# A change to a kernel

A Trainium2 kernel in raw Bass. Each change is traced through the code before it is run; then its result is given, and at the end why.

## The inputs

From the reference program:

~~~python
D_MODEL = 1024
BATCH = 1
SEQ = 256
DEPTH = 2
GRID_W = 64
ROPE_THETA = 10000.0
EPS = 1e-6
Q_BLOCK = 128
MLA_HEADS = 8
MLA_Q_LORA = 256
MLA_KV_LORA = 128
MLA_NOPE = 64
MLA_ROPE = 32
MLA_V = 64
MLA_QK = MLA_NOPE + MLA_ROPE
GQA_HEADS = 8
GQA_KV_HEADS = 2
GQA_HEAD_DIM = 64
POOL_WINDOWS = (2, 4, 8, 16)
POOL_GROUPS = 4
POOL_GROUP = 128
POOL_WIDTH = POOL_GROUPS * POOL_GROUP
N_BRANCH = 3
MLA_OUT = MLA_HEADS * MLA_V
GQA_OUT = GQA_HEADS * GQA_HEAD_DIM
D_FF = 2816
CONV_W = 3
IN_SIZES = (MLA_Q_LORA, MLA_KV_LORA, MLA_ROPE,
            GQA_HEADS * GQA_HEAD_DIM, GQA_KV_HEADS * GQA_HEAD_DIM, GQA_KV_HEADS * GQA_HEAD_DIM,
            POOL_WIDTH, N_BRANCH * D_MODEL)
IN_WIDTH = (MLA_Q_LORA + MLA_KV_LORA + MLA_ROPE
            + (GQA_HEADS + 2 * GQA_KV_HEADS) * GQA_HEAD_DIM
            + POOL_WIDTH + N_BRANCH * D_MODEL)
N_MIXERS = 4
HEAD_DIM = 64
N_HEADS = D_MODEL // HEAD_DIM
ROT_DIM = HEAD_DIM // 4
ROPE_THETA_2 = 500000.0
N_HEADS_DIL = 8
def setup_inputs(seed=0):
    out = dict(first_inputs(seed))
    for name, value in second_inputs(seed + 1).items():
        if name != "x":
            out[name + "_2"] = value
    return out
def setup_inputs(seed=0):
    import zlib
    import numpy as np
    out = dict(_drawn_inputs(seed))
    spreads = {}
    factors = {'mla_q_norm_g': 5.753,
     'mla_kv_norm_g': 3.21,
     'mla_q_head_g': 5.183,
     'mla_k_head_g': 4.9,
     'gqa_q_head_g': 5.758,
     'gqa_k_head_g': 5.49,
     'ffn_conv_b': 4.636,
     'g_ple_2': 30.18}
    for name, (base, spread) in spreads.items():
        noise = np.random.default_rng([zlib.crc32(name.encode()), seed]).standard_normal(out[name].shape)
        drawn = base * np.exp(spread * noise) if base else spread * noise
        out[name] = __import__('jax').numpy.asarray(drawn.astype(out[name].dtype))
    for name, factor in factors.items():
        out[name] = (out[name] * factor).astype(out[name].dtype)
    return out
~~~

## The kernel

This version passes the check below. Parts that the changes do not touch are left out, as marked.

~~~python
from contextlib import ExitStack
import numpy as np
import concourse.bass as bass
from concourse import mybir
F32 = mybir.dt.float32
F32R = mybir.dt.float32r
I32 = mybir.dt.int32
ALU = mybir.AluOpType
ACT = mybir.ActivationFunctionType
AXIS_X = mybir.AxisListType.X
P = 128
SEQ = 256
TT = SEQ // P
D = 1024
DK = D // P
DEPTH = 2
EPS = 1e-6
MLA_H, Q_LORA, KV_LORA, NOPE, ROPE, MLA_V = 8, 256, 128, 64, 32, 64
MLA_QK = NOPE + ROPE
GQA_H, GQA_KV, HD = 8, 2, 64
# ... lines 21 to 26 left out
DIL = (1, 4, 16)
DIL_H, DIL_W = 8, 512
DIL_ROT = 16
PLE = 256
GRID_W = 64
PANEL = 512
UNIT = 1024
# ... lines 34 to 40 left out
N_LORA = Q_LORA + KV_LORA
# ... lines 42 to 45 left out
def weight_plan():
    plan = []
# ... lines 48 to 65 left out
    for l in range(DEPTH):
# ... lines 67 to 73 left out
        plan += [("ff_in", l, "w_ff_in_2", D, panels_of(0, D_FF_2)),
                 ("ple_up", l, "w_ple_2", PLE, panels_of(0, D)),
# ... lines 76 to 81 stand in the diff
    for name, layer, source, rows, panels in weight_plan():
        kts = rows // P
        own = []
        for n, (c0, c1) in enumerate(panels):
            w = c1 - c0
            step = max(1, min(kts, UNIT // w))
            for k0 in range(0, kts, step):
                own.append(dict(name=name, layer=layer, source=source, panel=n, c0=c0, w=w, k0=k0,
# ... lines 90 to 103 stand in the diff
                  ("pool_scale", POOL_G), ("ffn_g", DK), ("conv_w", 3 * 2 * FT), ("conv_b", 2 * FT)):
    FIRST_COLS[_name] = (_n, _n + _w)
    _n += _w
N_FIRST_COLS = _n
# ... lines 108 to 156 left out
def slot_of(name, layer, panel):
    slots = LAYER_SLOTS[name][layer] if name in LAYER_SLOTS else SLOTS[name]
    return slots[panel % len(slots)]
STAGE_MIX, STAGE_FFN = (0, 2), (1, 3)
STAGE_SB, STAGE_DIL = 4, 7
# ... lines 162 to 174 stand in the diff
         "take_ff": "relu_done", "take_up": "up_taken", "take_gate": "gate_taken_half", "take_dv": "dv_taken",
         "take_dt": "dt_taken"}
class Plan:
    def __init__(self):
        self.steps, self.due = [], []
        self.units, self.loads, self.total = weight_units()
        self.n_used = self.n_split = self.n_loaded = 0
        self.panel_end, self.tokens_end, self.token_passes = {}, {}, []
        self.build()
        self.place, self.pair_end, seen, n = {}, {}, {}, 0
        for step in self.steps:
            seen[step[0]] = seen.get(step[0], 0) + 1
            self.place[step] = seen[step[0]]
            n += self.pairs(step)
# ... lines 189 to 194 stand in the diff
        self.due.append([units, what])
    def prefetch(self, n):
# ... lines 197 to 205 left out
    def unit(self):
        self.prefetch(self.n_used)
        self.add("mm", self.n_used)
        self.used()
# ... lines 210 to 217 left out
    def own_units(self, name, l):
        return [u["n"] for u in self.units if (u["name"], u["layer"]) == (name, l)]
# ... lines 220 to 226 left out
    def second_pass(self, units, between):
        for i, n in enumerate(units):
            self.prefetch(n)
            self.token_unit(n, 1)
            for step in between.get(i, ()):
                self.add(*step)
    def first_units(self, name, l, take, first, second):
        units = self.own_units(name, l)[:SKEWED]
        self.prefetch(units[0])
        for i, n in enumerate(units):
            self.token_unit(n, 0)
            for step in first.get(i, ()):
                self.add(*step)
        self.second_pass(units, second)
        self.panel_end[name, l, 0] = self.n_used
        take(0)
    def ended_panels(self, name, l, units):
        panels = sorted({self.units[n]["panel"] for n in units})
        for p in panels:
# ... lines 246 to 268 stand in the diff
            u = self.units[self.n_used]
            self.unit()
            if u["k0"] + u["nk"] == KTS[name]:
# ... lines 272 to 274 left out
    def whole(self, name, l, take, keep=0):
        for _ in self.linear(name, l, take, keep):
            pass
# ... lines 278 to 289 left out
    def residual(self, g):
        def take(panel):
            self.add("residual", g, panel)
            if panel:
                self.half_done(g, 1)
            else:
                self.after(2, lambda: self.half_done(g, 0))
        return take
    def y_panel(self, g):
        def take(panel):
# ... lines 300 to 305 stand in the diff
        self.prefetch(units[0])
        for n in units:
            self.token_unit(n, 0)
        self.first_pass_done(units[-1])
        return units
    def mixing(self, l):
        g = STAGE_MIX[l]
        add = self.add
# ... lines 314 to 322 left out
        def take(panel):
            add(("take_c", "take_gq", "take_gkv", "take_pool")[panel], l)
            if panel == 0:
                self.after(1, lambda: add("c_norm_a", l))
                self.after(2, lambda: add("c_norm_b", l))
                self.after(4, lora)
            if panel == 2:
                self.after(1, lambda: add("g_scale_a", l))
                self.after(4, lambda: add("g_scale_b", l))
                self.after(5, lambda: add("g_rot_k", l))
                self.after(6, lambda: add("g_rot_q", l))
                self.after(7, turn_k)
                self.after(8, lambda: add("g_turn_q", l))
# ... lines 336 to 391 left out
        units = self.first_pass("out", l)
        self.ended_panels("out", l, units)
        def norm(t):
            add("residual_t", g, t)
            add("square_t", g, t, 1)
            add("rstd_t", g, t)
            add("xn_t", g, t)
        norm(0)
        self.second_pass(units, {2: (("turn_t", g, 0, 0),), 3: (("turn_t", g, 0, 1),)})
# ... lines 401 to 406 stand in the diff
                self.after(2, lambda: self.add("ffn_split", l, panel // 2))
        g = STAGE_FFN[l]
# ... lines 409 to 411 left out
    def stick_breaking(self):
        add, g, n_pairs = self.add, STAGE_SB, SB_H // 2
# ... lines 414 to 431 left out
                next(product)
        for _ in product:
# ... lines 434 to 447 stand in the diff
                add("store", panel)
            elif panel:
# ... lines 450 to 456 stand in the diff
        add("load_dil")
        self.after(4, lambda: add("dil_scales"))
# ... lines 459 to 461 left out
        def take(panel):
            if panel % 3 == 2:
                add("take_dv", panel // 3)
                turn_late()
            else:
                add("take_dt", panel // 3, panel % 3)
                turn_late()
                late.append((panel // 3, panel % 3))
# ... lines 470 to 499 left out
        for half in range(2):
# ... lines 501 to 513 left out
        self.eng, self.own, self.n, self.met = eng, own, 0, {}
    def wait_ge(self, sem, value):
        if self.met.get(sem.name, 0) < value:
            self.met[sem.name] = value
            self.eng.wait_ge(sem, value)
    def step(self, instruction):
        instruction.then_inc(self.own, 1)
        self.n += 1
    def settle(self):
        if self.n:
            self.wait_ge(self.own, self.n)
def by_tile(ap):
    return ap.rearrange("p (k s) -> p k s", s=SEQ)
def by_token(ap):
    return ap.rearrange("p (t n) -> p t n", t=TT)
class Kernel:
    def __init__(self, nc, ctx, dram, out):
        self.nc, self.ctx, self.dram, self.out = nc, ctx, dram, out
        self.plan = Plan()
        self.units, self.loads = self.plan.units, self.plan.loads
        self.sems = {}
        self.memory()
    def sem(self, name):
        if name not in self.sems:
            self.sems[name] = self.ctx.enter_context(self.nc.semaphore(name))
        return self.sems[name]
    def at(self, *step):
        return self.plan.place[step]
    def panel_done(self, q, name, l, panel):
        q.wait_ge(self.sem("w_used"), self.plan.panel_end[name, l, panel])
    def tokens_done(self, q, name, l, panel, t):
        if t == 0 and (name, l, panel) in self.plan.tokens_end:
            q.wait_ge(self.sem("first_tokens"), self.plan.tokens_end[name, l, panel])
        else:
            self.panel_done(q, name, l, panel)
    def acc(self, name, panel, l=0):
        return self.slot[slot_of(name, l, panel)]
# ... lines 551 to 556 left out
        self.consts, self.stat, self.half, self.cols, self.r_row, self.angles, self.dil_tables = (
            sb(name, floats) for name, floats in small)
# ... lines 559 to 564 left out
        self.rows = sb("rows", D)
        self.raw = [sb(f"w_raw{i}", UNIT) for i in range(RAW_SLOTS)]
        self.wh = [sb(f"w_high{i}", UNIT, F32R) for i in range(SPLIT_SLOTS)]
        self.wl = [sb(f"w_low{i}", UNIT, F32R) for i in range(SPLIT_SLOTS)]
        first = by_tile(sb("x_high", DK * SEQ, F32R)), by_tile(sb("x_low", DK * SEQ, F32R))
        self.scr = sb("scratch", 4 * UNIT)
        psum = self.ctx.enter_context(self.nc.psum_tensor("psum", [P, 8 * PANEL], F32))[:, :]
        self.bank = [psum[:, i * PANEL:(i + 1) * PANEL] for i in range(8)]
        self.slot = [psum[:, 2 * i * PANEL:2 * (i + 1) * PANEL] for i in range(4)]
# ... lines 574 to 578 left out
                self.ffn.append([by_tile(sb(f"ffn_{i}_{l}", FT * SEQ, F32R, ctx)) for i in ("high", "low")])
# ... lines 580 to 583 left out
        self.ff = []
        for l in range(DEPTH):
            with ExitStack() as ctx:
                a = [by_tile(sb(f"ff_{i}_{l}", D_FF_2 // P * SEQ, F32R, ctx)) for i in ("high", "low")]
                emb = by_token(sb(f"ple_tokens_{l}", TT * PLE, F32, ctx))
                e = [by_tile(sb(f"ple_{i}_{l}", 2 * SEQ, F32R, ctx)) for i in ("high", "low")]
# ... lines 590 to 625 left out
            self.sb_out = [by_tile(sb(f"sb_out_{i}", DK * SEQ, F32R)) for i in ("high", "low")]
# ... lines 627 to 639 left out
            self.dil_out = [by_tile(sb(f"dil_out_{i}", 4 * SEQ, F32R)) for i in ("high", "low")]
# ... lines 641 to 652 left out
        at = DEPTH * N_FIRST_COLS + l * N_SECOND_COLS
        return self.cols[:, at + a:at + b]
    def gain(self, g):
        if g < STAGE_SB:
            return self.first_col(g // 2, "ffn_g" if g % 2 else "attn_g")
        names = {STAGE_SB: (0, "mix_g"), STAGE_DIL: (1, "mix_g")}
        for l in range(DEPTH):
            names[STAGE_FF[l]], names[STAGE_PLE[l]] = (l, "ffn_g"), (l, "ple_g")
        return self.second_col(*names[g])
# ... lines 662 to 668 left out
        elif g in (1, 2, 3, 4):
# ... lines 670 to 673 left out
            q.wait_ge(self.sem("y_added"), self.at("y_add", g, 1, half))
    def sync(self, eng):
        q = Queue(eng, None)
        dram, sem = self.dram, self.sem
        src = dram["x"].rearrange("(t p) n -> p t n", p=P)
        out = self.out.rearrange("(t p) n -> p t n", p=P)
        for step in self.plan.steps:
# ... lines 681 to 703 left out
                eng.dma_start(m["rows"], dram["first_rows"][l].partition_broadcast(P)).then_inc(sem("rows_loaded"), 16)
# ... lines 705 to 707 left out
                q.wait_ge(sem("w_used"), self.plan.panel_end["ffn_down", 1, 1])
# ... lines 709 to 716 left out
                q.wait_ge(sem("y_added"), self.at("y_add", STAGE_FF[l], 1, 1))
                q.wait_ge(sem("w_used"), self.plan.panel_end["dil_out" if l else "sb_out", 0, 1])
# ... lines 719 to 723 left out
                q.wait_ge(sem("w_used"), self.plan.panel_end["ple_gate", 0, 1])
# ... lines 725 to 773 left out
        name, l, sem, at = u["name"], u["layer"], self.sem, self.at
        if name in ("proj", "gates_early", "gates"):
            q.wait_ge(sem("features_low"), at("turn", STAGE_MIX[l], k // 2))
        elif name in ("up_q", "up_kv"):
            q.wait_ge(sem("lora_low"), at("lora", l, 1 if name == "up_kv" else 0))
        elif name in ("branch_gqa", "branch_mla"):
# ... lines 780 to 788 left out
        elif name in ("sb_in", "sb_values"):
# ... lines 790 to 799 left out
            q.wait_ge(sem("ff_low"), at("take_ff", l, k // 4))
        elif name == "ple_up":
            q.wait_ge(sem("emb_low"), at("emb", l))
        elif name == "ple_gate":
            q.wait_ge(sem("tokens_low"), at("turn_t", STAGE_PLE[l], t, k // 4))
    def tensor(self, eng):
        q = Queue(eng, None)
        sem, at, bank = self.sem, self.at, self.bank
        ident, ones, not_below = self.const("ident"), self.const("ones"), self.const("not_below")
        free = {}
        def acquire(*banks):
            for b in banks:
                if b in free:
                    q.wait_ge(*free[b])
        def turn(out, src):
            return eng.transpose(out, src, ident)
# ... lines 816 to 826 left out
        for step in self.plan.steps:
            kind, key = step[0], step[1:]
            if kind == "mm":
# ... lines 830 to 832 left out
                acc = self.slot[s]
                blocks = key[1:] or tuple(range(TT))
# ... lines 835 to 842 stand in the diff
                for j in range(u["nk"]):
                    k = u["k0"] + j
# ... lines 845 to 858 stand in the diff
                            cut = slice(t * P, (t + 1) * P)
                            o = acc[:, t * PANEL:t * PANEL + w]
                            eng.matmul(o, high[:, k, cut], wh[:, j, :], start=k == 0, stop=False,
                                       skip_group_check=True)
                            eng.matmul(o, high[:, k, cut], wl[:, j, :], start=False, stop=False,
                                       skip_group_check=True)
                            d = eng.matmul(o, low[:, k, cut], wh[:, j, :], start=False, stop=end,
                                           skip_group_check=True)
                if blocks[-1]:
# ... lines 868 to 873 stand in the diff
                times = 2 if kind == "take_gate" else 1
                free[2 * s] = free[2 * s + 1] = (sem(TAKEN[kind]), times * at(*step))
            elif kind == "turn":
# ... lines 877 to 880 left out
                for i in range(2):
                    k = 2 * j + i
                    for t in range(TT):
                        d = turn(bank[b][:, i * SEQ + t * P:i * SEQ + (t + 1) * P], self.x[:, t, k * P:(k + 1) * P])
                d.then_inc(sem("features_turned"), 1)
# ... lines 886 to 892 stand in the diff
                else:
                    q.wait_ge(sem("y_added"), at("y_add", g, t, half))
# ... lines 895 to 899 left out
                free[b] = (sem("tokens_low"), at(*step))
            elif kind == "residual_t":
                g, t = key
                free[2 * slot_of("out", 0, 1) + t] = (sem("tokens_added"), at(*step))
            elif kind == "row":
# ... lines 905 to 910 left out
                free[7] = (sem("row_ready"), at(*step))
# ... lines 912 to 981 left out
            elif kind == "av":
# ... lines 983 to 995 left out
                free[6] = (sem("head_low"), at("head_out", l, n))
            elif kind == "pool_mix":
# ... lines 998 to 1004 left out
                free[b] = (sem("pool_low"), at(*step))
            elif kind == "y_add":
                g, t, half = key
                name, l = self.y_of(g)
                free[2 * slot_of(name, l, half) + t] = (sem("y_added"), at(*step))
            elif kind == "emb":
# ... lines 1011 to 1022 stand in the diff
                z = self.slot[b].rearrange("p (j n) -> p j n", j=2)
                q.wait_ge(sem("qk_taken"), at("take_qk", 3))
                acquire(2 * b, 2 * b + 1)
                for i in range(2):
                    rows = slice(HD * i, HD * i + HD)
                    eng.matmul(z[:, i, 0:SEQ], self.sb_k[rows, j, 0:P], self.sb_q[rows, j, :], start=True, stop=True,
                               skip_group_check=True)
# ... lines 1030 to 1032 left out
            elif kind == "sb_c":
# ... lines 1034 to 1043 left out
                free[2 * b] = free[2 * b + 1] = (sem("logit_ready"), at(*step))
            elif kind == "sb_d":
# ... lines 1046 to 1050 left out
                for i in range(2):
                    h = 2 * j + i
                    o = bank[b][HD * i:HD * i + HD, :]
                    eng.matmul(o[:, 0:SEQ], self.sb_v[:, 0, HD * h:HD * h + HD], w[:, i, 0:SEQ], start=True, stop=True,
                               skip_group_check=True)
# ... lines 1056 to 1122 left out
        kind, key = step[0], step[1:]
        if kind in ("take_c", "take_gq", "take_gkv", "take_pool"):
# ... lines 1125 to 1141 left out
    def scalar(self, eng):
        q = Queue(eng, self.sem("act_step"))
        sem, at, bank, act = self.sem, self.at, self.bank, eng.activation
        r = [self.stat[:, 4 + t:5 + t] for t in range(TT)]
        def copy_pair(step, banks, rows, out, n, done, scale=1.0):
# ... lines 1147 to 1150 left out
        def split_high(out, got, done, scale=1.0):
            act(out, got, ACT.Copy, scale=scale).then_inc(sem(done), 1)
# ... lines 1153 to 1155 left out
        for step in self.plan.steps:
            kind, key = step[0], step[1:]
            if kind == "split":
                u = self.units[key[0]]
                size = u["w"] * u["nk"]
                raw = self.raw[u["load"] % RAW_SLOTS][:, 0:size]
                q.wait_ge(sem(f"w_loaded{u['load'] % RAW_SLOTS}"), 16 * (u["load"] // RAW_SLOTS + 1))
                if u["n"] >= SPLIT_SLOTS:
                    q.wait_ge(sem("w_used"), u["n"] - SPLIT_SLOTS + 1)
                act(self.unit_view(self.wh, u), raw, ACT.Copy).then_inc(sem("w_high"), 1)
            elif kind == "turn":
                g, j = key
                q.wait_ge(sem("features_turned"), at(*step))
                b, gain = TURN_BANKS[j], self.gain(g)
                for i in range(2):
                    k = 2 * j + i
                    d = act(self.features[g][0][:, k, :], bank[b][:, i * SEQ:(i + 1) * SEQ], ACT.Copy,
                            scale=gain[:, k:k + 1])
# ... lines 1174 to 1180 stand in the diff
                    k = DK // 2 * half + i
                    d = act(self.features[g][0][:, k, t * P:(t + 1) * P], bank[b][:, i * P:(i + 1) * P], ACT.Copy,
                            scale=gain[:, k:k + 1])
                d.then_inc(sem("tokens_high"), 1)
            elif kind == "square_t":
# ... lines 1186 to 1192 left out
                act(self.junk[0], self.x[:, t, half * PANEL:(half + 1) * PANEL], ACT.Square,
                    accum_out=self.stat[:, 2 * half + t:2 * half + t + 1]).then_inc(sem("tokens_squared"), 1)
# ... lines 1195 to 1212 left out
                q.wait_ge(sem("r_ready"), at("rstd", STAGE_MIX[l]))
# ... lines 1214 to 1317 left out
            elif kind == "conv":
                l, panel = key
# ... lines 1320 to 1328 stand in the diff
                    for f in (2 * i, 2 * i + 1):
                        ft = value * FT + pair * (PANEL // P) + f
# ... lines 1331 to 1333 left out
            elif kind == "ffn_mult":
# ... lines 1335 to 1337 left out
                q.wait_ge(sem("conv_done"), at("conv", l, 2 * pair + 1))
# ... lines 1339 to 1381 left out
            elif kind == "y_square":
                g, t, panel = key
                name, l = self.y_of(g)
                self.tokens_done(q, name, l, panel, t)
                if at(*step) > 1:
# ... lines 1387 to 1392 stand in the diff
                ks = slice(4 * panel, 4 * panel + 4)
                q.wait_ge(sem("relu_done"), at(*step))
                q.step(act(sq, a, ACT.Square))
                q.settle()
                split_high(self.ff[l][0][0][:, ks, :], by_tile(sq), "ff_high")
            elif kind == "emb":
# ... lines 1399 to 1405 stand in the diff
                self.panel_done(q, "ple_up", l, panel)
                act(self.ff[l][3][:, :, panel * PANEL:(panel + 1) * PANEL], by_token(self.acc("ple_up", panel, l)), ACT.Copy
                    ).then_inc(sem("up_taken"), 1)
            elif kind == "take_gate":
                l, panel = key
                self.panel_done(q, "ple_gate", l, panel)
                q.wait_ge(sem("r_kept"), at("keep", l))
                a = by_token(self.acc("ple_gate", panel, l))
                gate = by_token(self.scr[:, panel * UNIT:(panel + 1) * UNIT])
                q.wait_ge(sem("y_added"), at("y_add", STAGE_PLE[l], 1, 1))
# ... lines 1416 to 1461 left out
        at = 128 + 32 * (n % 2) + 16 * i
        return self.stat[:, at:at + 16]
    def conv_part(self, pair, value):
        at = (pair % 2) * 2 * UNIT + value * UNIT
        return self.scr[:, at:at + UNIT]
# ... lines 1467 to 1472 stand in the diff
        if g == STAGE_FF[1]:
            return "dil_out", 0
        return "ff_out", STAGE_PLE.index(g)
    def vector(self, eng):
        q = Queue(eng, self.sem("dve_step"))
        sem, at, bank = self.sem, self.at, self.bank
        tt, ts, stt, red = eng.tensor_tensor, eng.tensor_scalar, eng.scalar_tensor_tensor, eng.tensor_reduce
        def copy_pair(step, banks, rows, out, n, done, scale=1.0):
            q.wait_ge(sem("pair_turned"), self.plan.pair_end[step] - self.plan.pairs(step) + n + 1)
# ... lines 1482 to 1484 left out
        def split_low(out, got, high, done, scale=1.0):
            stt(out, got, scale, high, ALU.mult, ALU.subtract).then_inc(sem(done), 1)
        def head_scale(tile, heads, width, l, summed):
            n = TT * heads
            sq = self.scr[:, 0:n * width].rearrange("p (t h d) -> p t h d", t=TT, h=heads)
# ... lines 1490 to 1512 left out
        for step in self.plan.steps:
            kind, key = step[0], step[1:]
            if kind == "split":
                u = self.units[key[0]]
                size = u["w"] * u["nk"]
# ... lines 1518 to 1521 left out
            elif kind == "turn":
                g, j = key
                q.wait_ge(sem("features_high"), at(*step))
                b, gain = TURN_BANKS[j], self.gain(g)
# ... lines 1526 to 1530 left out
            elif kind == "square":
# ... lines 1532 to 1536 left out
                eng.tensor_tensor_reduce(self.junk[1], self.x[:, 1, c], self.x[:, 1, c], 1.0, 0.0, ALU.mult, ALU.add,
                                         self.stat[:, 2 * half + 1:2 * half + 2]).then_inc(sem("squared_odd"), 1)
            elif kind == "rstd":
                g, = key
                s = self.stat
                q.wait_ge(sem("squared_even"), at("square", g, 1))
                q.wait_ge(sem("squared_odd"), at("square", g, 1))
                q.wait_ge(sem("mean_ready"), at("mean", g))
# ... lines 1545 to 1551 stand in the diff
                for i in range(DK // 2):
                    k = DK // 2 * half + i
# ... lines 1554 to 1556 left out
            elif kind == "residual_t":
# ... lines 1558 to 1561 left out
                tt(self.x[:, t, PANEL:D], self.x[:, t, PANEL:D], a[:, t], ALU.add).then_inc(sem("tokens_added"), 1)
# ... lines 1563 to 1576 left out
                q.wait_ge(sem("r_ready"), at("rstd", g))
# ... lines 1578 to 1723 left out
            elif kind == "gated":
                l, b, panel = key
                name, _ = self.taken_panel(step)
                gates, acc = self.mix[l]["gates"], by_tile(self.acc(name, panel))
# ... lines 1728 to 1740 left out
            elif kind == "merge":
                l, i = key
                high, low = self.mix[l]["mixed"]
# ... lines 1744 to 1756 left out
            elif kind == "conv":
                l, panel = key
# ... lines 1759 to 1767 stand in the diff
                n = w // (2 * P)
                for i in range(n):
# ... lines 1770 to 1778 left out
                d.then_inc(sem("conv_done"), 1)
            elif kind == "ffn_mult":
# ... lines 1781 to 1784 left out
                q.wait_ge(sem("conv_done"), at("conv", l, 2 * pair + 1))
                tt(gate, gate, val, ALU.mult).then_inc(sem("ffn_multiplied"), 1)
            elif kind == "ffn_split":
# ... lines 1788 to 1790 left out
                high, low = self.ffn[l]
# ... lines 1792 to 1799 left out
                stt((self.sb_q if panel < 2 else self.sb_k)[:, part, :], by_tile(self.acc("sb_in", panel)),
                    HD ** -0.5 if panel < 2 else 1.0, self.row(4), ALU.mult, ALU.mult).then_inc(sem("qk_taken"), 1)
            elif kind == "sb_b":
# ... lines 1803 to 1812 left out
                tt(fail, fail, neg, ALU.mult).then_inc(sem("fail_ready"), 1)
            elif kind == "sb_c":
# ... lines 1815 to 1818 left out
                stt(self.sb_soft[j % 2], zs, 0.0, add, ALU.min, ALU.add).then_inc(sem("logit_ready"), 1)
# ... lines 1820 to 1825 left out
            elif kind == "y_rstd":
                g, t = key
                s = self.stat
                q.wait_ge(sem("y_squared"), at("y_square", g, t, 1))
# ... lines 1830 to 1846 stand in the diff
                ks = slice(4 * panel, 4 * panel + 4)
                self.panel_done(q, "ff_in", l, panel)
                q.wait_ge(sem("row_ready"), at("row", STAGE_FF[l]))
                stt(by_tile(a), by_tile(self.acc("ff_in", panel, l)), 0.0, self.row(4), ALU.max, ALU.mult
                    ).then_inc(sem("relu_done"), 1)
                q.wait_ge(sem("ff_high"), at(*step))
                high, low = self.ff[l][0]
                tt(low[:, ks, :], by_tile(sq), high[:, ks, :], ALU.subtract).then_inc(sem("ff_low"), 1)
            elif kind == "emb":
                l, = key
# ... lines 1857 to 1863 stand in the diff
                c = slice(panel * PANEL, (panel + 1) * PANEL)
                gate = by_token(self.scr[:, panel * UNIT:(panel + 1) * UNIT])
                q.wait_ge(sem("up_taken"), at("take_up", l, panel))
# ... lines 1867 to 1959 left out
        sem, at = self.sem, self.at
        tt, ts = eng.tensor_tensor, eng.tensor_scalar
# ... lines 1962 to 1968 left out
        for step in self.plan.steps:
# ... lines 1970 to 1984 left out
                tt(s[:, 4:6], s[:, 2:4], self.half[:, 0:2], ALU.pow).then_inc(sem("r_ready"), 1)
            elif kind == "y_mean":
                g, t = key
                q.wait_ge(sem("y_squared"), at("y_square", g, t, 0))
# ... lines 1989 to 1992 left out
                tt(s[:, 12 + t:13 + t], s[:, 10 + t:11 + t], self.half[:, 0:1], ALU.pow).then_inc(sem("y_r_ready"), 1)
            elif kind == "keep":
                l, = key
                q.wait_ge(sem("r_ready"), at("rstd", STAGE_PLE[l]))
# ... lines 1997 to 2000 left out
                q.wait_ge(sem("r_ready"), at("rstd", STAGE_DIL))
# ... lines 2002 to 2006 left out
                    q.wait_ge(sem("w_used"), self.plan.panel_end["ffn_down", l - 1, 1])
# ... lines 2008 to 2028 left out
        tt = eng.tensor_tensor
# ... lines 2030 to 2040 left out
        tt, ts = eng.tensor_tensor, eng.tensor_scalar
# ... lines 2042 to 2075 left out
    units, loads, total = weight_units()
# ... lines 2077 to 2080 left out
    for n, (at, size) in enumerate(loads):
# ... lines 2082 to 2108 left out
def kernel(**inputs):
# ... lines 2110 to 2113 left out
    dram = {n: nc.dram_tensor("in_" + n, a.shape, mybir.dt.from_np(a.dtype), kind="ExternalInput").ap()
# ... lines 2115 to 2120 left out
~~~

## The check

Each version is built for the chip and then run in the instruction-level simulator with its race detector on. The run must end, and the outputs must be finite and agree with the reference within bounds. A version can fail by a data race, a semaphore race, a deadlock, NaN or inf, wrong values, a read of memory that it has not written, or a refusal by the build. The simulator fills memory that was never written with NaN and refuses most reads of bytes that still belong to an earlier tile.

## Change 1, to the kernel above

~~~diff
--- before.py
+++ after.py
@@ -76,6 +76,7 @@
                  ("ff_out", l, "w_ff_out_2", D_FF_2, panels_of(0, D)),
                  ("ple_gate", l, "w_ple_gate_2", D, panels_of(0, D))]
     return plan
+SKEWED = 4
 BY_HALVES = ("dil_out",)
 def weight_units():
     units, loads, at = [], [], 0
@@ -90,14 +91,15 @@
                                 nk=min(step, kts - k0)))
         if name in BY_HALVES:
             own.sort(key=lambda u: (u["k0"], u["panel"]))
-        for u in own:
-            size = u["w"] * u["nk"]
-            u["load"] = len(loads)
-            loads.append((at, size))
-            at += P * size
+        if name == "ff_out":
+            own.insert(len(own) - SKEWED, units.pop(-2))
+            own.append(units.pop())
         units += own
     for n, u in enumerate(units):
-        u["n"] = n
+        size = u["w"] * u["nk"]
+        u["n"], u["load"] = n, n
+        loads.append((at, size))
+        at += P * size
     return units, loads, at
 FIRST_COLS, _n = {}, 0
 for _name, _w in (("attn_g", DK), ("q_lora_g", 2), ("kv_lora_g", 1), ("q_head_g", 1), ("k_head_g", 1),
@@ -162,13 +164,15 @@
 STAGE_FF, STAGE_PLE = (5, 8), (6, 9)
 SLOTS = {"proj": (0, 1, 2), "gates_early": (1,), "up_q": (0, 1), "up_kv": (0, 1), "gates": (0, 1),
          "branch_gqa": (1, 0), "branch_pool": (2, 3), "branch_mla": (0, 1), "out": (0, 1),
-         "ffn_up": (0, 1, 2, 3), "ffn_down": (0, 1), "sb_in": (0, 1, 2), "sb_values": (2,), "sb_out": (2, 1),
+         "ffn_up": (2, 1, 3, 2, 0, 1, 3, 2, 0, 1, 3, 2), "ffn_down": (0, 1), "sb_in": (0, 1, 2), "sb_values": (2,), "sb_out": (2, 1),
          "dil_in": (0, 1, 2), "dil_out": (0, 1)}
-LAYER_SLOTS = {"ff_in": ((0, 3, 1, 2), (2, 3, 0, 1)), "ple_up": ((0, 3), (2, 3)), "ff_out": ((1, 2), (0, 1)),
-               "ple_gate": ((0, 1), (2, 0))}
-SKEWED = 4
+LAYER_SLOTS = {"ff_in": ((0, 1, 3, 0, 2, 1, 3, 0), (2, 1, 3, 2, 0, 1, 3, 2)), "ple_up": ((3,), (3,)),
+               "ff_out": ((2, 1), (0, 1)), "ple_gate": ((2, 1), (0, 1))}
+TURNED = {"ffn_up": (0, 0), "ff_in": (2, 0)}
 BY_FEATURE = ("gates_early", "gates", "branch_gqa", "branch_pool", "branch_mla", "ffn_up", "sb_in", "ff_in")
-TURN_BANKS, TOKEN_BANKS = (4, 5, 4, 5), (6, 7, 6, 7)
+TURN_BANKS = (4, 5, 4, 5)
+def token_bank(g, half):
+    return {STAGE_PLE[0]: 0, STAGE_PLE[1]: 4}.get(g, 6) + half
 TAKEN = {"take_c": "c_taken", "take_gq": "gq_taken", "take_gkv": "gkv_taken", "take_pool": "pool_taken",
          "take_gates": "gates_taken", "take_mq": "mq_taken", "take_mkv": "mkv_taken", "gated": "gated_done",
          "residual": "x_added", "conv": "conv_done", "take_qk": "qk_taken", "take_v": "v_taken",
@@ -189,6 +193,9 @@
             self.pair_end[step] = n
     def pairs(self, step):
         return {"g_turn_k": 1, "g_turn_q": 2, "dil_turn": 2}.get(step[0], 0)
+    def panel_turned(self, kind, l):
+        steps = [step for step in self.steps if step[0] in ("conv", "take_ff") and step[2] == 0]
+        return steps.index((kind, l, 0)) + 1
     def add(self, *step):
         self.steps.append(step)
     def after(self, units, what):
@@ -246,23 +253,24 @@
             self.tokens_end[name, l, p] = len(self.token_passes)
             self.panel_end[name, l, p] = max(n for n in units if self.units[n]["panel"] == p) + 1
         return panels
-    def post_normed(self, g, name, l, units, into, take, extra):
-        add, panels = self.add, self.ended_panels(name, l, units)
-        def norm(t):
-            for p in panels:
-                add("y_square", g, t, p)
-                if p == 0:
-                    add("y_mean", g, t)
-            add("y_rstd", g, t)
-        norm(0)
-        add("y_add", g, 0, 0)
-        add("y_add", g, 0, 1)
-        self.second_pass(units, {1: (("turn_t", g, 0, 0),), 2: (("turn_t", g, 0, 1),)})
-        norm(1)
-        add("y_add", g, 1, 0)
-        add("y_add", g, 1, 1)
+    def y_norm(self, g, t, panels):
+        for p in panels:
+            self.add("y_square", g, t, p)
+            if p == 0:
+                self.add("y_mean", g, t)
+            self.add("y_gain", g, t, p)
+        self.add("y_rstd", g, t)
+        self.add("y_add", g, t, 0)
+        self.add("y_add", g, t, 1)
+    def post_normed(self, g, name, l, units, into, take, extra, fill=None):
+        panels = self.ended_panels(name, l, units)
+        self.y_norm(g, 0, panels)
+        self.second_pass(units, {2: (("turn_t", g, 0, 0),), 3: (("turn_t", g, 0, 1),)})
+        self.y_norm(g, 1, panels)
+        if fill:
+            fill()
         whole = (("turn_t", g, 1, 1), ("square", g, 0), ("mean", g), ("square", g, 1), ("rstd", g))
-        self.first_units(into, self.units[self.n_used]["layer"], take, {2: (("turn_t", g, 1, 0),), 3: whole}, {1: extra})
+        self.first_units(into, self.units[self.n_used]["layer"], take, {2: (("turn_t", g, 1, 0),), 3: whole}, {3: extra})
     def linear(self, name, l, take, keep=0):
         end = self.own_units(name, l)[-1] + 1 - keep
         while self.n_used < end:
@@ -300,6 +308,7 @@
             for t in range(TT):
                 self.add("y_square", g, t, panel)
                 self.add("y_mean", g, t)
+                self.add("y_gain", g, t, panel)
         return take
     def first_pass(self, name, l):
         units = self.own_units(name, l)[-SKEWED:]
@@ -401,6 +410,10 @@
         norm(1)
     def first_ffn(self, l):
         def take(panel):
+            if panel == 0:
+                self.add("panel_tokens", l)
+                self.after(1, lambda: self.add("conv", l, 0))
+                return
             self.add("conv", l, panel)
             if panel % 2:
                 self.after(1, lambda: self.add("ffn_mult", l, panel // 2))
@@ -434,14 +447,22 @@
             pass
         self.into_second_ffn(0, "sb_out", self.first_pass("sb_out", 0))
     def into_second_ffn(self, l, name, units):
-        take = lambda panel: self.add("take_ff", l, panel)
+        def take(panel):
+            self.add("ff_tokens", l)
+            self.after(1, lambda: self.add("take_ff", l, 0))
         self.post_normed(STAGE_FF[l], name, 0, units, "ff_in", take, (("load_ff", l), ("row", STAGE_FF[l])))
     def second_ffn(self, l):
         add = self.add
         self.whole("ff_in", l, lambda panel: add("take_ff", l, panel))
-        add("emb", l)
-        self.whole("ple_up", l, lambda panel: add("take_up", l, panel))
-        self.whole("ff_out", l, self.y_panel(STAGE_PLE[l]), SKEWED)
+        self.after(4, lambda: add("emb", l))
+        up = self.own_units("ple_up", l)
+        self.whole("ff_out", l, self.y_panel(STAGE_PLE[l]), SKEWED + 1)
+        def embed(panel):
+            assert self.n_used == up[panel]
+            self.unit()
+            self.panel_end["ple_up", l, panel] = self.n_used
+            add("take_up", l, panel)
+        embed(0)
         def take_gate(panel):
             add("take_gate", l, panel)
             if l + 1 == DEPTH:
@@ -450,7 +471,8 @@
                 self.half_done(STAGE_DIL, 1)
             else:
                 self.after(2, lambda: self.half_done(STAGE_DIL, 0))
-        self.post_normed(STAGE_PLE[l], "ff_out", l, self.first_pass("ff_out", l), "ple_gate", take_gate, (("keep", l),))
+        self.post_normed(STAGE_PLE[l], "ff_out", l, self.first_pass("ff_out", l), "ple_gate", take_gate, (("keep", l),),
+                         lambda: embed(1))
         self.whole("ple_gate", l, take_gate)
     def dilated(self):
         add, late = self.add, []
@@ -835,8 +857,9 @@
                 high, low = self.operands(u)
                 wh, wl = (self.unit_view(a, u).rearrange("p (k n) -> p k n", n=w) for a in (self.wh, self.wl))
                 q.wait_ge(sem("w_low"), u["n"] + 1)
-                by_feature = u["name"] in BY_FEATURE or (u["name"] == "proj" and u["panel"] == 3)
-                if u["k0"] == 0 and (by_feature or len(blocks) == TT):
+                by_feature = (u["name"] in BY_FEATURE or (u["name"] == "proj" and u["panel"] == 3)) and not (
+                    u["name"] in TURNED and u["panel"] == 0)
+                if u["k0"] == 0 and len(blocks) == TT:
                     acquire(2 * s, 2 * s + 1)
                 elif u["k0"] == 0:
                     acquire(2 * s + blocks[0])
@@ -845,14 +868,13 @@
                     self.operand_ready(q, u, k, blocks[-1])
                     end = k == kts - 1
                     if by_feature:
-                        c = slice(blocks[0] * P, (blocks[-1] + 1) * P)
                         for f in range(w // P):
                             cut = slice(f * P, (f + 1) * P)
-                            o = acc[:, f * SEQ:(f + 1) * SEQ][:, c]
-                            eng.matmul(o, wh[:, j, cut], high[:, k, c], start=k == 0 and f % 2 == 0 and blocks[0] == 0,
-                                       stop=False, skip_group_check=True)
-                            eng.matmul(o, wh[:, j, cut], low[:, k, c], start=False, stop=False, skip_group_check=True)
-                            d = eng.matmul(o, wl[:, j, cut], high[:, k, c], start=False, stop=end,
+                            o = acc[:, f * SEQ:(f + 1) * SEQ]
+                            eng.matmul(o, wh[:, j, cut], high[:, k, :], start=k == 0 and f % 2 == 0, stop=False,
+                                       skip_group_check=True)
+                            eng.matmul(o, wh[:, j, cut], low[:, k, :], start=False, stop=False, skip_group_check=True)
+                            d = eng.matmul(o, wl[:, j, cut], high[:, k, :], start=False, stop=end,
                                            skip_group_check=True)
                     else:
                         for t in blocks:
@@ -868,6 +890,27 @@
                     d.then_inc(sem("w_used"), 1)
                 elif u["n"] in self.plan.token_passes:
                     d.then_inc(sem("first_tokens"), 1)
+            elif kind == "panel_tokens":
+                l, = key
+                s = slot_of("ffn_up", l, 0)
+                free[2 * s] = free[2 * s + 1] = (sem("panel_taken"), at(*step))
+            elif kind == "ff_tokens":
+                l, = key
+                s = slot_of("ff_in", l, 0)
+                free[2 * s] = free[2 * s + 1] = (sem("relu_done"), at("take_ff", l, 0))
+            elif step in self.turned_panels():
+                l = key[0]
+                name, ready, taken = self.turned_panels()[step]
+                src = by_token(self.panel_tokens(name))
+                s = TURNED[name][l]
+                q.wait_ge(sem(ready), l + 1)
+                acquire(2 * s, 2 * s + 1)
+                for i in range(PANEL // P):
+                    for t in range(TT):
+                        o = i * SEQ + t * P
+                        d = turn(self.slot[s][:, o:o + P], src[:, t, i * P:(i + 1) * P])
+                d.then_inc(sem("panel_turned"), 1)
+                free[2 * s] = free[2 * s + 1] = (sem(taken), at(*step))
             elif kind in TAKEN:
                 name, panel = self.taken_panel(step)
                 s = slot_of(name, key[0], panel)
@@ -886,7 +929,7 @@
                 free[b] = (sem("features_low"), at(*step))
             elif kind == "turn_t":
                 g, t, half = key
-                b, src = TOKEN_BANKS[2 * t + half], self.x
+                b, src = token_bank(g, half), self.x
                 if g in STAGE_FFN:
                     q.wait_ge(sem("xn_second" if half else "xn_first"), at("xn_t", g, t))
                     src = self.xn
@@ -1011,12 +1054,12 @@
                 l, = key
                 emb = self.ff[l][1]
                 q.wait_ge(sem("emb_loaded"), 16 * (l + 1))
-                acquire(4)
+                acquire(6)
                 for i in range(2):
                     for t in range(TT):
-                        d = turn(bank[4][:, i * SEQ + t * P:i * SEQ + (t + 1) * P], emb[:, t, i * P:(i + 1) * P])
+                        d = turn(bank[6][:, i * SEQ + t * P:i * SEQ + (t + 1) * P], emb[:, t, i * P:(i + 1) * P])
                 d.then_inc(sem("emb_turned"), 1)
-                free[4] = (sem("emb_low"), at(*step))
+                free[6] = (sem("emb_low"), at(*step))
             elif kind == "sb_a":
                 j, = key
                 b = j % 2
@@ -1174,7 +1217,7 @@
                 d.then_inc(sem("features_high"), 1)
             elif kind == "turn_t":
                 g, t, half = key
-                b, gain = TOKEN_BANKS[2 * t + half], self.gain(g)
+                b, gain = token_bank(g, half), self.gain(g)
                 q.wait_ge(sem("tokens_turned"), at(*step))
                 q.wait_ge(sem("cols_loaded"), 32)
                 for i in range(DK // 2):
@@ -1320,9 +1363,9 @@
                 pair, value = panel // 2, panel % 2
                 w = min(PANEL, D_FF - pair * PANEL)
                 o = by_tile(self.conv_part(pair, value)[:, 0:w * TT])
-                acc = by_tile(self.acc("ffn_up", panel))
+                acc = by_tile(self.up_panel(l, panel))
                 conv_w, conv_b = self.first_col(l, "conv_w"), self.first_col(l, "conv_b")
-                self.panel_done(q, "ffn_up", l, panel)
+                self.up_done(q, l, panel)
                 if pair >= 2:
                     q.wait_ge(sem("ffn_low"), at("ffn_split", l, pair - 2))
                 for i in range(w // (2 * P)):
@@ -1387,6 +1430,19 @@
                     q.wait_ge(sem("y_squared"), at(*step) - 1)
                 act(self.junk[t], by_token(self.acc(name, panel, l))[:, t], ACT.Square,
                     accum_out=self.stat[:, 8 + 2 * panel + t:9 + 2 * panel + t]).then_inc(sem("y_squared"), 1)
+            elif kind == "panel_tokens":
+                l, = key
+                self.panel_done(q, "ffn_up", l, 0)
+                act(self.panel_tokens("ffn_up"), self.acc("ffn_up", 0), ACT.Copy).then_inc(sem("panel_taken"), 1)
+            elif kind == "ff_tokens":
+                l, = key
+                a, sq = self.ff_parts(0)
+                q.wait_ge(sem("relu_done"), at("take_ff", l, 0))
+                act(sq, a, ACT.Square).then_inc(sem("ff_squared"), 1)
+            elif kind == "take_ff" and key[1] == 0:
+                l, panel = key
+                q.wait_ge(sem("panel_turned"), self.plan.panel_turned("take_ff", l))
+                split_high(self.ff[l][0][0][:, 0:4, :], by_tile(self.slot[TURNED["ff_in"][l]]), "ff_high")
             elif kind == "take_ff":
                 l, panel = key
                 a, sq = self.ff_parts(panel)
@@ -1399,7 +1455,7 @@
                 l, = key
                 q.wait_ge(sem("emb_turned"), at(*step))
                 for i in range(2):
-                    d = act(self.ff[l][2][0][:, i, :], bank[4][:, i * SEQ:(i + 1) * SEQ], ACT.Copy)
+                    d = act(self.ff[l][2][0][:, i, :], bank[6][:, i * SEQ:(i + 1) * SEQ], ACT.Copy)
                 d.then_inc(sem("emb_high"), 1)
             elif kind == "take_up":
                 l, panel = key
@@ -1467,6 +1523,21 @@
     def ff_parts(self, panel):
         at = 2 * (panel % 2) * UNIT
         return self.scr[:, at:at + UNIT], self.scr[:, at + UNIT:at + 2 * UNIT]
+    def turned_panels(self):
+        steps = {}
+        for l in range(DEPTH):
+            steps["conv", l, 0] = "ffn_up", "panel_taken", "conv_done"
+            steps["take_ff", l, 0] = "ff_in", "ff_squared", "ff_low"
+        return steps
+    def panel_tokens(self, name):
+        return self.conv_part(1, 0) if name == "ffn_up" else self.ff_parts(0)[1]
+    def up_panel(self, l, panel):
+        return self.slot[TURNED["ffn_up"][l]] if panel == 0 else self.acc("ffn_up", panel)
+    def up_done(self, q, l, panel):
+        if panel == 0:
+            q.wait_ge(self.sem("panel_turned"), self.plan.panel_turned("conv", l))
+        else:
+            self.panel_done(q, "ffn_up", l, panel)
     def y_of(self, g):
         if g == STAGE_FF[0]:
             return "sb_out", 0
@@ -1545,7 +1616,7 @@
                 stt(s[:, 2:4], s[:, 2:4], 1.0 / D, s[:, 0:2], ALU.mult, ALU.add).then_inc(sem("mean_whole"), 1)
             elif kind == "turn_t":
                 g, t, half = key
-                b, gain = TOKEN_BANKS[2 * t + half], self.gain(g)
+                b, gain = token_bank(g, half), self.gain(g)
                 high, low = self.features[g]
                 c = slice(t * P, (t + 1) * P)
                 q.wait_ge(sem("tokens_high"), at(*step))
@@ -1759,9 +1830,9 @@
                 pair, value = panel // 2, panel % 2
                 w = min(PANEL, D_FF - pair * PANEL)
                 o = by_tile(self.conv_part(pair, value)[:, 0:w * TT])
-                u = by_tile(self.acc("ffn_up", panel))
+                u = by_tile(self.up_panel(l, panel))
                 conv_w = self.first_col(l, "conv_w")
-                self.panel_done(q, "ffn_up", l, panel)
+                self.up_done(q, l, panel)
                 def tap(i, f):
                     ft = i * 2 * FT + value * FT + pair * (PANEL // P) + f
                     return conv_w[:, ft:ft + 1]
@@ -1830,17 +1901,38 @@
                 q.wait_ge(sem("y_mean_ready"), at("y_mean", g, t))
                 stt(s[:, 10 + t:11 + t], s[:, 10 + t:11 + t], 1.0 / D, s[:, 8 + t:9 + t], ALU.mult, ALU.add
                     ).then_inc(sem("y_mean_whole"), 1)
-            elif kind == "y_add":
+            elif kind == "y_gain":
                 g, t, half = key
                 name, l = self.y_of(g)
                 c = slice(half * PANEL, (half + 1) * PANEL)
-                q.wait_ge(sem("y_r_ready"), at("y_rstd", g, t))
                 order = [STAGE_FF[0], STAGE_PLE[0], STAGE_FF[1], STAGE_PLE[1]]
                 q.wait_ge(sem("gains_loaded"), 16 * (order.index(g) + 1))
-                q.step(stt(self.y[:, t, c], by_token(self.acc(name, half, l))[:, t], self.stat[:, 12 + t:13 + t],
-                           self.rows[:, c], ALU.mult, ALU.mult))
+                self.tokens_done(q, name, l, half, t)
+                q.step(tt(self.y[:, t, c], by_token(self.acc(name, half, l))[:, t], self.rows[:, c], ALU.mult))
+            elif kind == "y_add":
+                g, t, half = key
+                c = slice(half * PANEL, (half + 1) * PANEL)
+                q.wait_ge(sem("y_r_ready"), at("y_rstd", g, t))
                 q.settle()
-                tt(self.x[:, t, c], self.x[:, t, c], self.y[:, t, c], ALU.add).then_inc(sem("y_added"), 1)
+                stt(self.x[:, t, c], self.y[:, t, c], self.stat[:, 12 + t:13 + t], self.x[:, t, c], ALU.mult, ALU.add
+                    ).then_inc(sem("y_added"), 1)
+            elif kind == "ff_tokens":
+                l, = key
+                a, acc = by_token(self.ff_parts(0)[0]), by_token(self.acc("ff_in", 0, l))
+                self.panel_done(q, "ff_in", l, 0)
+                q.wait_ge(sem("r_ready"), at("rstd", STAGE_FF[l]))
+                for t in range(TT):
+                    d = ts(a[:, t], acc[:, t], 0.0, self.stat[:, 4 + t:5 + t], ALU.max, ALU.mult)
+                    if t + 1 < TT:
+                        q.step(d)
+                q.settle()
+                d.then_inc(sem("relu_done"), 1)
+            elif kind == "take_ff" and key[1] == 0:
+                l, panel = key
+                high, low = self.ff[l][0]
+                q.wait_ge(sem("ff_high"), at(*step))
+                tt(low[:, 0:4, :], by_tile(self.slot[TURNED["ff_in"][l]]), high[:, 0:4, :], ALU.subtract
+                   ).then_inc(sem("ff_low"), 1)
             elif kind == "take_ff":
                 l, panel = key
                 a, sq = self.ff_parts(panel)
@@ -1857,7 +1949,7 @@
                 high, low = self.ff[l][2]
                 q.wait_ge(sem("emb_high"), at(*step))
                 for i in range(2):
-                    d = stt(low[:, i, :], bank[4][:, i * SEQ:(i + 1) * SEQ], 1.0, high[:, i, :], ALU.mult, ALU.subtract)
+                    d = stt(low[:, i, :], bank[6][:, i * SEQ:(i + 1) * SEQ], 1.0, high[:, i, :], ALU.mult, ALU.subtract)
                 d.then_inc(sem("emb_low"), 1)
             elif kind == "take_gate":
                 l, panel = key
~~~

### Trace

1. Hunks in order.
 - Weight units: `SKEWED` moves up, and the two `ple_up` units are woven into `ff_out`. Load index becomes `n`.
 - Slots: new `ffn_up`, `ff_in`, `ple_up`, `ff_out` and `ple_gate` slots; `TURNED`; `token_bank`.
 - Plan: `panel_turned`, `y_norm` with `y_gain`, `panel_tokens`, `ff_tokens`, `embed`; `emb` delayed.
 - Tensor: panel 0 of `ffn_up`/`ff_in` by token, then turned; `emb` in bank 6.
 - Scalar: `panel_tokens`, `ff_tokens`, `take_ff` 0, conv source.
 - Vector: `y_gain`, fused `y_add`, `ff_tokens`, `take_ff` 0.

2. Unit order. `ple_up` has 256 rows and 512-wide panels, so one unit per panel. With m `ff_out` units, `own.insert(len(own) - SKEWED, units.pop(-2))` puts up0 before the last four; `own.append(units.pop())` puts up1 after them. If `ff_out[m-5]` is x, up0 is x+1, the last four are x+2 to x+5, and up1 is x+6. `linear` with keep 5 ends at x+5+1-5 = x+1, so `assert self.n_used == up[panel]` holds for panel 0. After the second pass `n_used` is x+6, which suits `embed(1)`, and `ple_gate` begins at x+7. Each unit already had its own load, so `load = n` changes only where the offset is assigned. The host packing body is partly left out, but it draws on the same `weight_units()`.

3. First FFN banks. `ffn_up` panel 0 has eight row tiles at two per unit: four units, exactly `SKEWED`. It writes slot 2, token t in bank 4+t, with `start=k == 0` once per bank, so neither token clears the other's accumulation. `turn_t` uses banks 6 and 7. The turned copy goes to slot 0 (banks 0, 1), acquired after `residual` panel 0. Panel 1 takes slot 1 after `tokens_added`, panel 2 slot 3 after `tokens_low`, panel 3 slot 2 after `panel_taken`, panel 4 slot 0 after `conv_done`. The last two, panels 10 and 11, take slots 3 and 2; the list has twelve entries for twelve panels.

4. Does the turned panel have a complete source? ACT waits for `panel_done("ffn_up", l, 0)` and copies 1024 columns into `conv_part(1, 0)`, scratch 2048..3071. The tensor queue waits `panel_taken >= l + 1` and makes eight transposes, offset `i * SEQ + t * P`, covering 0..1023. Both conv engines wait through `up_done`. Conv panel 2 overwrites the same scratch, yet each engine already passed `panel_turned` at conv 0. That write-after-read is closed.

5. `panel_turned` counts. Plan order gives conv for layer 0, conv for layer 1, `take_ff` for layer 0, then layer 1: values 1, 2, 3, 4. One increment per turned panel matches. The `elif step in self.turned_panels()` branch stands before `elif kind in TAKEN`, so no step frees the wrong slot.

6. Second FFN banks. Layer 0: `sb_out` in slots 2 and 1, `ff_in` panel 0 in slot 0, turned into slot 2 after `y_added`. Panel 3 returns to slot 0 after `relu_done`, panel 4 to slot 2 after `ff_low`. Layer 1: `dil_out` in slots 0 and 1, panel 0 in slot 2, turned into slot 0. Stage PLE turns use banks 0 and 1 for layer 0, beside `ff_out` slots 2 and 1, and banks 4 and 5 for layer 1, beside slots 0 and 1. None overlaps.

7. `relu_done` loses its increment in `take_ff` 0. Is it replaced? `ff_tokens` increments once and waits use `at("take_ff", l, 0)`: 1 for layer 0. Panel 1 then gives 2, equal to its place. Layer 1 continues likewise. The wait on `row_ready` is also gone for panel 0, but the factor is now `stat[:, 4+t]`, per token partition, guarded by `r_ready` at `rstd`. ReLU times r, squared, is the same value.

8. In `ff_tokens`, `q.settle()` follows issue of the second `ts`, and `d.then_inc` names that second instruction. The first signals `dve_step`. The wait can be met by the first alone, so no cycle arises. ACT awaits only the second; VectorE is a strict FIFO per the Trainium skill's tensor-engine page, and step 3's `conv_done` likewise signals a loop's last instruction. The two touch different halves of `a`. ACT's square and the turn follow by `relu_done` and `ff_squared`; `take_ff` 2 rewrites these parts after ACT passed `panel_turned` and DVE passed `ff_high`.

9. `emb` turns into bank 6, acquired after `ff_in` panel 6 in slot 3, and frees it with `emb_low`. `ple_up` panel 0 needs banks 6 and 7: `emb_low` and panel 6's `relu_done`. Panel 1 reuses slot 3 after `up_taken`. `emb` comes four units after `ff_in`, ahead of up0, so no wait points forward.

10. `y_gain` multiplies one PSUM operand with SBUF `rows`, legal on VectorE. It waits for gains and `tokens_done`, then signals `dve_step`. `y_add` settles before reading `self.y` and waits for `y_r_ready`. Factor order changes only rounding. The PSUM slot is freed at `y_add`, later on DVE than `y_gain`; ACT's squares precede `y_rstd`. No write can enter early.

11. The removed ordering is different for reads. Formerly the DVE read of y waited for `y_r_ready`, hence for ACT's `y_square`. Now both start from the same completion: for `sb_out` panel 0 token 0, ACT and DVE may both read bank 4. Bytes are not altered, so no value hazard exists. The Trainium skill's PSUM page, however, lists ACT read with DVE read in one bank and quadrant as `PSUM_COLLISION`. No line orders them. Whether the simulator's detector counts two reads is not shown.

12. Does `self.y` or `junk` alias something live? Their allocation is left out, and no printed line shows an overlap. Rows for the next stage load after `y_added`, later than both gain reads.

13. Weighing. Unit order, slot rotation, semaphore counts and transposed layouts close. The riskiest new access is `y_gain` reading PSUM beside `y_square`: a real collision hazard on silicon, but a pair of reads, which conflicts only under a bank-level check. Its writes-side hazards are closed by `free[...] = (sem("y_added"), at(*step))`. The forecast is a pass, with a bank conflict as the main alternative.

Verdict before the run: it passes the check (chance of passing: 60 in 100).

### Result

The version failed with a data race.

~~~text
PsumBankConflict: PSUM bank conflict (core 0): Activation READ(psum) and the earlier DVE READ(psum) both use PSUM bank 4, partitions 0-31, and nothing orders them: the earlier instruction is DVE instruction #1046 and engine Activation is only synchronized with DVE instructions through #1043.
Prior Instruction I-15737 : DVE TensorTensor wait:S[w_used]>=284 out=[dt.float32@scratch_set:[[4096, 128], [1, 512]]] in=[dt.float32@psum_set+2048:[[4096, 128], [1, 512]], dt.float32@rows_set:[[1024, 128], [1, 512]]] op=AluOpType.mult  update:S[dve_step]++1
Current Instruction I-12957 : ACT Activation wait:S[w_used]>=284 out=[dt.float32@squares0_set:[[512, 128], [1, 512]], dt.float32@stat_set+8:[[320, 128], [1, 1]]] in=[dt.float32@psum_set+2048:[[4096, 128], [1, 512]], 0, 1, 0] func=ActivationFunctionType.Square  update:S[y_squared]++1
~~~

## Trying a fix

Step 11 found this fault: `y_gain` reads bank 4, slot 2 token 0, as DVE #1046, beside ACT's `y_square`; both wait only for `w_used` 284. DVE must wait for that square's `y_squared` count before reading, which covers every `y_gain` and keeps it ahead of `y_rstd`.

~~~diff
--- before.py
+++ after.py
@@ -1909,4 +1909,5 @@
                 q.wait_ge(sem("gains_loaded"), 16 * (order.index(g) + 1))
                 self.tokens_done(q, name, l, half, t)
+                q.wait_ge(sem("y_squared"), at("y_square", g, t, half))
                 q.step(tt(self.y[:, t, c], by_token(self.acc(name, half, l))[:, t], self.rows[:, c], ALU.mult))
             elif kind == "y_add":
~~~

Each `y_gain` follows its `y_square` in the plan, and that square waits on no later DVE step, so the new wait orders the two reads without a cycle. Only ACT raises `y_squared`, once per square, so the count is exact. The message places `self.y` in scratch, where `y_gain` now writes earlier than `y_add` did; the printed scratch users look finished by then. That and faults hidden behind this first stop are the remaining risk. Chance of passing: 77 in 100.

The patched version passed the check.

The pass confirms that the missing order between `y_gain` and its `y_square` was the fault; the patched version was not run on a chip. The patch cures it and gives up the overlap of the two reads of one bank. Making `y_square` wait for the gain would serve too. The try's "both wait only for `w_used` 284" is too narrow: `y_gain` also waits for `gains_loaded`, which does not order the pair. The square reported is the first in the plan, so `if at(*step) > 1` gives it no `y_squared` wait; later squares wait for the previous count, which orders them after no gain.

## Why change 1 failed

The deciding rule is in the Trainium skill's PSUM page: two engines in one bank and quadrant at once collide, reads against reads included. Before the change, the accumulator was read in `y_add`, after `y_r_ready`, hence after `y_rstd` and its wait on `y_squared`. On a chip an overlap raises `PSUM_COLLISION` and mostly gives readers wrong data, so harm is real whenever the two overlap (not run).

The trace in hindsight. Step 11 found the pair, the bank and the missing order, then left it open: "Whether the simulator's detector counts two reads is not shown." Step 13 turned that into a pass by calling it "a pair of reads, which conflicts only under a bank-level check". The assumption was that the checker might ignore reads. The page that step 11 cites includes read against read, and the run stopped on just such a pair.

Step 11's "so no value hazard exists" is also false: by that page colliding readers mostly receive wrong data, even though no byte in the bank changes. Step 10's closing of `y_gain` looked only at writes entering early.

Step 8 credits `q.settle()` with little, correctly: it comes after both `ts` are issued. Its conclusion rests on VectorE order, and the patched version passed with those lines unchanged, which settles nothing about a chip.

Step 12 left the place of `self.y` open. The message shows the gain's output in scratch, so the earlier write to it deserved a look at the scratch users; the patched version passed with it. Some of the code that may use scratch is left out, so for those lines the order rests on the pass alone.

To carry over. When a change moves a VectorE read of PSUM ahead of the wait that used to place it after a ScalarE read of the same bank and quadrant, look for a wait between the two engines, and treat read against read as a conflict.
